# A change to a kernel

A Trainium2 kernel in raw Bass. Each change is traced through the code before it is run; then its result is given, and at the end why.

## The inputs

From the reference program:

~~~python
D_MODEL = 1024
BATCH = 1
SEQ = 512
DEPTH = 1
NSA_HEADS = 16
NSA_KV_GROUPS = 4
NSA_Q_PER_GROUP = NSA_HEADS // NSA_KV_GROUPS
NSA_HEAD_DIM = 64
CMP_BLOCK = 32
CMP_STRIDE = 16
CMP_HIDDEN = 4 * NSA_HEAD_DIM
SEL_BLOCK = 64
SEL_TOPK = 8
WINDOW = 512
Q_BLOCK = 64
SSM_D_INNER = 2 * D_MODEL
SSM_HEAD_DIM = 64
SSM_HEADS = SSM_D_INNER // SSM_HEAD_DIM
SSM_GROUPS = 4
SSM_STATE = 128
SSM_CONV = 4
SSM_CHUNK = 128
FFN_HIDDEN = 2816
FFN_CONV = 3
Q_W = NSA_HEADS * NSA_HEAD_DIM
KV_W = NSA_KV_GROUPS * NSA_HEAD_DIM
NSA_GATE_W = 3 * NSA_HEADS
SSM_BC_W = SSM_GROUPS * SSM_STATE
SSM_XBC_W = SSM_D_INNER + 2 * SSM_BC_W
IN_SIZES = (Q_W, KV_W, KV_W, KV_W, KV_W, KV_W, KV_W, NSA_GATE_W, SSM_D_INNER, SSM_XBC_W, SSM_HEADS, D_MODEL, D_MODEL)
IN_W = Q_W + 6 * KV_W + NSA_GATE_W + SSM_D_INNER + SSM_XBC_W + SSM_HEADS + 2 * D_MODEL
EPS = 1e-6
NEG_INF = -1e30
kernel_name = 'hybrid_nsa_ssd_convglu_block'
~~~

The reference program's inputs, by name, type and shape:

~~~text
x: float32 [1, 512, 1024]
norm1_w: float32 [1, 1024]
w_in: float32 [1, 1024, 9808]
nsa_q_gain: float32 [1, 64]
nsa_k_gain: float32 [1, 3, 64]
cmp_pe_k: float32 [1, 32, 64]
cmp_pe_v: float32 [1, 32, 64]
cmp_wk1: float32 [1, 2048, 256]
cmp_wk2: float32 [1, 256, 64]
cmp_wv1: float32 [1, 2048, 256]
cmp_wv2: float32 [1, 256, 64]
ssm_conv_w: float32 [1, 4, 3072]
ssm_conv_b: float32 [1, 3072]
ssm_dt_bias: float32 [1, 32]
ssm_a_log: float32 [1, 32]
ssm_d: float32 [1, 32]
ssm_norm_w: float32 [1, 2048]
w_proj_a: float32 [1, 1024, 1024]
w_proj_b: float32 [1, 2048, 1024]
w_out: float32 [1, 1024, 1024]
norm2_w: float32 [1, 1024]
ffn_w_up: float32 [1, 1024, 5632]
ffn_conv_w: float32 [1, 3, 5632]
ffn_conv_b: float32 [1, 5632]
ffn_w_down: float32 [1, 2816, 1024]
~~~

## The kernel

This version passes the check below. Parts that the changes do not touch are left out, as marked.

~~~python
from contextlib import ExitStack
import concourse.bass as bass
from concourse import mybir
F32 = mybir.dt.float32
F32R = mybir.dt.float32r
I32 = mybir.dt.int32
ALU = mybir.AluOpType
ACT = mybir.ActivationFunctionType
AX = mybir.AxisListType
ds = bass.ds
P = 128
T = 512
NT = T // P
D = 1024
KD = D // P
G = 4
R = 4
DH = 64
NH = G * R
NC = (T - 32) // 16 + 1
SH = 32
SE = SH // G
SD = 2048
# ... lines 24 to 27 left out
C_Q, C_KC, C_VC, C_KS, C_VS, C_KW, C_VW = 0, 1024, 1280, 1536, 1792, 2048, 2304
C_GATE, C_Z, C_X = 2560, 2608, 4656
C_B, C_C = C_X + SD, C_X + SD + 512
C_DT, C_GA, C_GB = 7728, 7760, 8784
# ... lines 32 to 48 stand in the diff
    def value(self):
        return self.base + self.k if self.i is None else self.i * self.per + (self.base + self.k)
    def done(self, ins):
        ins.then_inc(self.sem, 1)
        self.k += 1
    def fence(self):
        self.eng.wait_ge(self.sem, self.value())
    def loop(self, i, per):
        self.base, self.k, self.i, self.per = self.base + self.k, 0, i, per
    def end(self, trips):
        assert self.k == self.per, (self.k, self.per)
        self.base, self.k, self.i = self.base + trips * self.per, 0, None
# ... lines 61 to 63 left out
def program(nc, io, out, spill):
    with ExitStack() as ctx:
        def sb(name, shape, dt=F32, c=ctx):
            return c.enter_context(nc.sbuf_tensor(name, shape, dt))
# ... lines 68 to 78 left out
        newton = [sb(f"newton{i}", [P, 32]) for i in range(4)]
        hstage = [sb(f"hstage{i}", [P, T]) for i in range(2)]
# ... lines 81 to 86 stand in the diff
        negdist = sb("negdist", [P, T], c=ph1)
        cmask = sb("cmask", [P, T], c=ph1)
        negdist_c = sb("negdist_c", [P, NT, NC], c=ph1)
# ... lines 90 to 98 left out
        vc_all = sb("vc_all", [NC, G, DH], c=ph1)
# ... lines 100 to 109 left out
        hid = sb("hid", [P, 4, G * NC], c=pre)
        kv_c = sb("kv_c", [NC, 2, G, DH], c=pre)
# ... lines 112 to 118 stand in the diff
        tokn = [sb(f"tokn{i}", [P, NT, P], c=ph1) for i in range(2)]
# ... lines 120 to 129 stand in the diff
        negmx = [sb(f"negmx{i}", [P, NT], c=ph1) for i in range(2)]
# ... lines 131 to 135 left out
        ysp = [[sb(f"y{h}{i}", [P, T], F32R, ph1) for h in ("hi", "lo")] for i in range(2)]
# ... lines 137 to 145 left out
        piece_b = sb("piece_b", [P, 2 * WID], c=ph1)
# ... lines 147 to 153 stand in the diff
        CBm = piece_b[:, 4 * T:5 * T].rearrange("p (c n) -> p c n", c=NT)
        zs = piece_c[:, :].rearrange("p (c t) -> p c t", c=NT)
# ... lines 156 to 168 stand in the diff
        otok = [sb(f"otok{i}", [P, NT, P], c=ph3) for i in range(2)]
        otile = [sb(f"otile{i}", [P, NT, P], c=ph3) for i in range(2)]
        u_rw = sb("u_raw", [P, 2 * T], c=ph3)
# ... lines 172 to 178 stand in the diff
        tb = [bank("t0"), bank("t1")]
        s0, s1, s2, ob = bank("s0"), bank("s1"), bank("s2"), bank("ob")
        w_loaded = [sem("w_loaded0"), sem("w_loaded1")]
        w_hi, w_lo, mm_done, g_rel = sem("w_hi"), sem("w_lo"), sem("mm_done"), sem("g_rel")
# ... lines 183 to 185 left out
        t_fill, t_rel = sem("t_fill"), sem("t_rel")
# ... lines 187 to 191 left out
        dec_ready, hid_ready, kc_ready, gates_ready = (sem(n) for n in (
            "dec_ready", "hid_ready", "kc_ready", "gates_ready"))
        tokn_ready, gcopy_ready = sem("tokn_ready"), sem("gcopy_ready")
        s_fill, s_rel, c_sub, c_exp, pc_ready = (sem(n) for n in (
# ... lines 196 to 205 left out
        ya_loaded, yb_loaded, xr_loaded = sem("ya_loaded"), sem("yb_loaded"), sem("xr_loaded")
        mrg_ready, m_hi, m_lo = sem("mrg_ready"), sem("m_hi"), sem("m_lo")
        x1_ready, o_ready = sem("x1_ready"), sem("o_ready")
# ... lines 209 to 219 stand in the diff
        @block.sync
        def _(sp):
            def load(u, slot, parts):
                if not isinstance(u, int) or u >= 2:
                    if isinstance(u, int):
                        sp.wait_ge(w_lo, u - 1)
                    else:
                        wait_alone(sp, w_lo, u - 1, sp_passed)
                for dst, src in parts:
                    sp.dma_start(dst, src).then_inc(w_loaded[slot], 16)
            def halves(slot, w, kt=8):
                v = w.rearrange("(k p) n -> p k n", p=P)
                h = kt // 2
                return [(wraw[slot][:, 0:h, :], v[:, 0:h, :]), (wraw[slot][:, h:kt, :], v[:, h:kt, :])]
            def sides(slot, w, m, v, n):
                return [(wraw[slot][:, :, 0:m], w.rearrange("(k p) n -> p k n", p=P)),
                        (wraw[slot][:, :, m:m + n], v.rearrange("(k p) n -> p k n", p=P))]
            x_v = io["x"][0].rearrange("(i p) d -> p i d", p=P)
            for i in range(NT):
                sp.dma_start(xt[:, i, :], x_v[:, i, :]).then_inc(x_loaded, 16)
            load(0, 0, sides(0, w_in_cols(C_GATE, 48), 48, w_in_cols(C_DT, 80), 80))
            load(1, 1, halves(1, w_in_cols(C_KC)))
            for q, name in enumerate(("cmp_wk1", "cmp_wv1")):
                sp.dma_start(cw1[q][:, :, :], io[name][0].rearrange("(k p) n -> p k n", p=P)).then_inc(c_loaded, 16)
            for q, name in enumerate(("cmp_wk2", "cmp_wv2")):
# ... lines 245 to 289 stand in the diff
            out_unit(0, 0)
            out_unit(1, 1)
            sp.wait_ge(bar[1], 3)
            for i in range(NT):
                sp.dma_start(xres[:, i, :], x_v[:, i, :]).then_inc(xr_loaded, 16)
# ... lines 295 to 297 left out
            with sp.Fori(0, FB) as j:
                for q in range(2):
                    slot = (U_UP + q) % 2
                    load(j * 2 + (U_UP + q), slot, halves(slot, io["ffn_w_up"][0, :, ds(j * P + F * q, P)]))
            with sp.Fori(0, KD // 2) as m2:
                for j in range(2):
                    for q in range(3):
                        slot = (U_DN + 3 * j + q) % 2
# ... lines 306 to 343 left out
        def _(pe):
# ... lines 345 to 347 left out
            def transposes(tau, par, pieces):
                fill(tau)
                for dst, src in pieces:
                    n = src.shape[0]
                    last = nc.tensor.transpose(dst, src, ident[0:n, 0:n])
                last.then_inc(t_fill, 1)
            def gemm(B, par, units, movs):
                pe.wait_ge(g_rel, B - 1) if (not isinstance(B, int) or B >= 2) else None
                total = sum(n for _, _, n in units)
                k = 0
                for u, slot, n in units:
                    pe.wait_ge(w_lo, u + 1)
                    for kk in range(n):
                        hi, lo = movs[0][:, k, :], movs[1][:, k, :]
                        w, wl = whi[slot][:, kk, :], wlo[slot][:, kk, :]
                        nc.tensor.matmul(gb[par][:, :], w, hi, start=k == 0, stop=False)
                        nc.tensor.matmul(gb[par][:, :], w, lo, start=False, stop=False)
                        ins = nc.tensor.matmul(gb[par][:, :], wl, hi, start=False, stop=k == total - 1)
                        k += 1
                    ins.then_inc(mm_done, 1)
            def pre_gemm(b):
                gemm(b, b % 2, [(b, b % 2, 8)], hT)
# ... lines 370 to 380 left out
            pe.wait_ge(g_rel, 1)
# ... lines 382 to 384 left out
            for q in range(2):
                for m in range(2):
                    for k in range(16):
                        ins = nc.tensor.matmul(tb[0][:, 2 * q + m:2 * q + m + 1], cw1[q][:, k, P * m:P * (m + 1)],
# ... lines 389 to 395 stand in the diff
            for q in range(2):
                for m in range(2):
                    for k in range(16):
                        o = (2 * q + m) * G * NC
                        ins = nc.tensor.matmul(tb[1][:, o:o + G * NC].rearrange("p (g c) -> p g c", g=G),
# ... lines 401 to 406 stand in the diff
                for gg in range(G):
                    for m in range(2):
                        o = (q * G + gg) * DH
# ... lines 410 to 421 stand in the diff
                ins = nc.tensor.transpose(tb[0][:, 32 * gg:32 * gg + NC],
                                          kdup[:, gg, :, :].rearrange("p a d -> p (a d)"), ident[0:NC, 0:NC])
            ins.then_inc(t_fill, 1)
            pe.drain().then_inc(bar[2], 1)
            with pe.Fori(0, G) as g:
                def T_(k):
                    return g * TG + (TP + k), (TP + k) % 2
# ... lines 429 to 449 stand in the diff
                    transposes(tau, par, [(tb[par][:, P * i:P * (i + 1)], tokn[b % 2][:, i, :]) for i in range(NT)])
                pe.wait_ge(t_rel, g * TG + (TP + K_BACK + 4))
                pe.wait_ge(gcopy_ready, g + 1)
# ... lines 453 to 474 left out
                for n in range(8):
# ... lines 476 to 488 stand in the diff
                        transposes(tau, par, [(tb[par][:, P * (i - j):P * (i - j + 1)],
                                               prob[n % 2][:, off[i] + P * j:off[i] + P * (j + 1)])
                                              for i in range(j, NT)])
# ... lines 492 to 507 stand in the diff
                        tau, par = T_(K_XZ + 2 * c + q)
                        transposes(tau, par, [(tb[par][:, P * b:P * (b + 1)], src[:, b, P * c:P * (c + 1)])
# ... lines 510 to 528 left out
                pe.wait_ge(t_rel, g * TG + (TP + K_BT + 2))
                for c in range(3):
                    tau, par = T_(K_ST + c)
# ... lines 532 to 537 stand in the diff
                    yb = (ob, s0)[c % 2]
# ... lines 539 to 550 left out
                    if k % 2 == 1 and k < 7:
                        cc = c + 1
                        tau, par = T_(K_YO + c)
                        pe.wait_ge(state_ready, g * 3 + cc)
# ... lines 555 to 560 stand in the diff
                    transposes(tau, par, [(tb[par][:, P * c:P * (c + 1)], zs[:, c, P * b:P * (b + 1)])
                                          for c in range(NT)])
# ... lines 563 to 586 stand in the diff
                transposes(tau, par, [(tb[par][:, P * i:P * (i + 1)], src[:, P * i:P * (i + 1)]) for i in range(NT)])
            pe.wait_ge(m_lo, KD)
# ... lines 589 to 609 left out
        def _(act):
            seq = Count(act, act_seq)
            def hi(u, slot):
                if not isinstance(u, int) or u >= 2:
                    act.wait_ge(mm_done, u - 1)
                act.wait_ge(w_loaded[slot], 16 * u + (32 if slot == 0 else 16))
                nc.scalar.activation(whi[slot][:, :, :], wraw[slot][:, :, :], ACT.Copy).then_inc(w_hi, 1)
# ... lines 617 to 667 left out
            def stack_tokens(b):
                act.wait_ge(mm_done, b + 1)
                q, blk = (b - 1) // 2, (b - 1) % 2
                src = gb[b % 2]
# ... lines 672 to 684 left out
            nc.scalar.activation(spt[0][:, :, :], tb[1][:, :].rearrange("p (i n) -> p i n", i=NT)[:, :, 48:80],
                                 ACT.Copy).then_inc(t_rel, 1)
            t_wait(10)
            nc.scalar.activation(pebias[:, :], tb[0][:, 0:4], ACT.Copy).then_inc(t_rel, 1)
# ... lines 689 to 698 stand in the diff
                ins = nc.scalar.activation(hid[:, q, :], tb[1][:, q * G * NC:(q + 1) * G * NC], ACT.Silu,
                                           bias=pebias[:, q:q + 1])
# ... lines 701 to 710 stand in the diff
            act.drain().then_inc(bar[2], 1)
            act.wait_ge(bar[2], 3)
            for i in range(2):
                act.sem_inc(st_done[i], 32)
            with act.Fori(0, G) as g:
                seq.loop(g, ACT_GRP)
                def T_(k):
                    return g * TG + (TP + k), (TP + k) % 2
                def took(b):
                    u = g * GROUP_BLOCKS + (U_GRP + b)
                    hi(u + 2, (U_GRP + b) % 2)
                    return gb[(B_GRP + b) % 2]
                def evac_tok(b):
                    tau, par = T_(K_TOK + b)
# ... lines 725 to 732 stand in the diff
                    if q >= 2:
                        act.wait_ge(conv_done, g * 6 + (q - 1))
                    nc.scalar.activation(xraw[q % 2][:, :], src[:, :], ACT.Copy).then_inc(g_rel, 1)
# ... lines 736 to 757 stand in the diff
                def spill_hi(e, buf, make):
# ... lines 759 to 761 left out
                    nc.scalar.activation(ysp[buf][0][:, :], ycopy[:, :], ACT.Copy).then_inc(y_hi, 1)
# ... lines 763 to 766 left out
                for n in range(8):
# ... lines 768 to 773 left out
                    if n == 4:
# ... lines 775 to 787 stand in the diff
# ... lines 788 to 790 left out
                        nc.scalar.activation(pT[:, offT[j]:offT[j] + w], tb[par][:, 0:w], ACT.Copy).then_inc(t_rel, 1)
# ... lines 792 to 797 stand in the diff
                    nc.scalar.activation(Xt[:, c, :], tb[par][:, :], ACT.Copy).then_inc(t_rel, 1)
                    t_wait(tau + 1)
                    nc.scalar.activation(zs[:, c, :], tb[1 - par][:, :], ACT.Silu).then_inc(t_rel, 1)
# ... lines 801 to 806 left out
                def seg_e(k):
# ... lines 808 to 810 left out
                    nc.scalar.activation(Ldec[k % 2][:, :, :].rearrange("p h n -> p (h n)"), (s1, s2)[k % 2][:, :],
                                         ACT.Exp).then_inc(seg_exp, 1)
                seg_e(0)
                seg_e(1)
                for c in range(3):
                    tau, par = T_(K_ST + c)
# ... lines 817 to 822 stand in the diff
                    if k % 2 == 1 and k < 7:
                        tau, par = T_(K_YO + k // 2)
                        t_wait(tau)
                        nc.scalar.activation(yoff[:, k // 2, :], tb[par][:, :], ACT.Copy).then_inc(t_rel, 1)
                    if k >= 3 and k % 2 == 1:
# ... lines 828 to 830 left out
# ... lines 831 to 839 stand in the diff
                    t_wait(tau)
                    nc.scalar.activation(ycopy[:, :], tb[par][:, :], ACT.Copy,
                                         scale=pcol[:, 2, ds(g * 4 + (SN + b), 1)]).then_inc(t_rel, 1)
                    e = 2 + b
                    act.wait_ge(st_done[b % 2], g * 96 + 32 * (e // 2 + 1))
                    act.wait_ge(t_rel, tau + 1)
                    nc.scalar.activation(ysp[b % 2][0][:, :], ycopy[:, :], ACT.Copy).then_inc(y_hi, 1)
                    spill_out(e, b % 2, g * 4 + (8 + b))
# ... lines 848 to 877 stand in the diff
                for j in range(2):
                    hi(m2 * 2 + (U_OUT + j + 2), (U_OUT + j) % 2)
                    nc.scalar.activation(ochan[j][:, :], gb[(B_OUT + j) % 2][:, :], ACT.Copy).then_inc(g_rel, 1)
                for j in range(2):
# ... lines 882 to 884 left out
                    nc.scalar.activation(otok[j][:, :, :].rearrange("p i n -> p (i n)"), tb[par][:, :], ACT.Copy).then_inc(t_rel, 1)
# ... lines 886 to 925 left out
        def _(dve):
# ... lines 927 to 1008 left out
# ... lines 1009 to 1014 stand in the diff
                    dve.wait_ge(t_rel, g * TG + (TP + k + 1))
# ... lines 1016 to 1023 left out
                for b in range(4):
                    rs = rstd[:, 8 * b:8 * b + 8].rearrange("p (i a) -> p i a", i=NT)
                    src = tok[:, b, :, :].rearrange("p i (a d) -> p i a d", a=2)
# ... lines 1027 to 1033 left out
                    else:
                        for a in range(2):
                            ins = V.tensor_tensor(tokn[b % 2][:, :, DH * a:DH * (a + 1)], src[:, :, a, :],
                                                  rs[:, :, a:a + 1].broadcast_to((P, NT, DH)), ALU.mult)
                            if a == 0:
# ... lines 1039 to 1045 stand in the diff
                def conv(q):
                    col = g * 4 + q if q < 4 else g + (16 if q == 4 else 20)
                    w = [pcol[:, 0, ds(col + (24 * s + CW), 1)] for s in range(4)]
                    x_, y_ = xraw[q % 2], xc[:, q, :]
                    dve.wait_ge(g_rel, g * GROUP_BLOCKS + (B_GRP + BX + q + 1))
# ... lines 1051 to 1063 left out
                seq.fence()
# ... lines 1065 to 1078 stand in the diff
                                ALU.subtract).then_inc(c_sub, 1)
# ... lines 1080 to 1118 left out
                def spill_lo(e, buf):
                    dve.wait_ge(y_hi, g * 6 + (e + 1))
                    V.tensor_tensor(ysp[buf][1][:, :], ycopy[:, :], ysp[buf][0][:, :].bitcast(F32),
                                    ALU.subtract).then_inc(y_lo, 1)
                for n in range(8):
                    scale(n)
                    if n % 2 == 1 and n < 7:
                        head_bias(n // 2 + 1)
                        seq.fence()
                    if n < 7:
# ... lines 1129 to 1135 stand in the diff
                def heads(ap):
# ... lines 1137 to 1197 left out
                    spill_lo(2 + b, b % 2)
# ... lines 1199 to 1223 stand in the diff
            dve.sem_inc(o_ready, 2)
            dve.sem_inc(u_conv, 2)
            dve.wait_ge(xr_loaded, 64)
            with dve.Fori(0, KD // 2) as m2:
                for j in range(2):
                    dve.wait_ge(t_rel, m2 * 2 + (T_OUT + j + 1))
                    cols = ds((m2 * 2 + j) * P, P)
# ... lines 1231 to 1240 left out
            with dve.Fori(0, FB) as j:
# ... lines 1242 to 1258 left out
                sl = lambda t: t[:, ds(j, 1), :].rearrange("p a t -> p (a t)")
# ... lines 1260 to 1278 left out
    arrays, io = {}, {}
# ... lines 1280 to 1282 left out
        io[name] = nc.dram_tensor(f"in_{name}", a.shape, mybir.dt.from_np(a.dtype), kind="ExternalInput").ap()
    out = nc.dram_tensor("out", (1, T, D), F32, kind="ExternalOutput").ap()
    spill = nc.dram_tensor("spill", (2, 24, P, T), F32, kind="Internal").ap()
# ... lines 1286 to 1288 left out
~~~

## The check

Each version is built for the chip and then run in the instruction-level simulator with its race detector on. The run must end, and the outputs must be finite and agree with the reference within bounds. A version can fail by a data race, a semaphore race, a deadlock, NaN or inf, wrong values, a read of memory that it has not written, or a refusal by the build. The simulator fills memory that was never written with NaN and refuses most reads of bytes that still belong to an earlier tile.

## Change 1, to the kernel above

~~~diff
--- before.py
+++ after.py
@@ -32,17 +32,19 @@
 CW, CB_, QG, KG = 0, 96, 120, 121
 FW01, PEK, PEV = 0, 88, 104
 FW2, FBI, N1, N2, SN = 0, 44, 88, 96, 104
-PRE_BLOCKS = 5
+PRE_BLOCKS = 9
 GROUP_BLOCKS = 14
+GATE_BLOCKS = 2 * KD
 U_GRP = B_GRP = PRE_BLOCKS
-U_MRG = B_MRG = PRE_BLOCKS + G * GROUP_BLOCKS
-U_OUT, B_OUT = U_MRG + 5 * KD, B_MRG + 4 * KD
+U_GAT = B_GAT = PRE_BLOCKS + G * GROUP_BLOCKS
+U_MRG = B_MRG = U_GAT + GATE_BLOCKS - 4
+U_OUT, B_OUT = U_MRG + 3 * KD, B_MRG + 2 * KD
 U_UP, B_UP = U_OUT + KD, B_OUT + KD
 U_DN, B_DN = U_UP + 2 * FB, B_UP + 2 * FB
 UNITS = U_DN + 3 * KD
-BQA, BQB, BKS, BKW, BX, BB, BC, BZ = 0, 1, 2, 3, 4, 8, 9, 10
+BX, BB, BC, BZ, BF = 0, 4, 5, 6, 10
 ACT_GRP = 2
-DVE_GRP = 138
+DVE_GRP = 141
 class Count:
     def __init__(self, eng, sem):
         self.eng, self.sem, self.base, self.k, self.i, self.per = eng, sem, 0, 0, None, 0
@@ -81,6 +83,7 @@
         ph12 = ExitStack()
         hT = [sb("hT_hi", [P, KD, T], F32R, ph12), sb("hT_lo", [P, KD, T], F32R, ph12)]
         ph1 = ExitStack()
+        chan = sb("chan", [P, 4, T], c=ph1)
         tri_le = sb("tri_le", [P, P], c=ph1)
         gt = sb("strict_gt", [P, P], c=ph1)
         ones = sb("ones", [P, P], c=ph1)
@@ -112,7 +115,6 @@
         sq_c = sb("sq_c", [NC, G, DH], c=pre)
         kdup = sb("kdup", [NC, G, 2, DH], c=pre)
         pre.close()
-        chan = [sb(f"chan{i}", [P, T], c=ph1) for i in range(2)]
         tok = sb("tok", [P, 4, NT, P], c=ph1)
         sq = sb("sq", [P, NT, P], c=ph1)
         ss = sb("ss", [P, 4, 8], c=ph1)
@@ -120,10 +122,10 @@
         qT = [sb(f"qT{i}", [P, T], c=ph1) for i in range(2)]
         kT = [sb(f"kT{i}", [P, T], c=ph1) for i in range(2)]
         kcg = sb("kcg", [P, NC], c=ph1)
-        vcg = sb("vcg", [NC, DH], c=ph1)
+        vcg = sb("vcg", [P, R, DH], c=ph1)
         hbias = [sb(f"hbias{i}", [P, T], c=ph1) for i in range(2)]
         cbias = sb("cbias", [P, NT, R, NC], c=ph1)
-        cs = sb("cs", [P, NT, R, NC], c=ph1)
+        cs = sb("cs", [P, NT, R, 32], c=ph1)
         cstat = sb("cstat", [P, 3, NT * R], c=ph1)
         WID = 1280
         off = {3: 0, 2: 512, 1: 896, 0: 1152}
@@ -147,7 +149,7 @@
         piece_c = sb("piece_c", [P, R * T], c=ph1)
         sneg = [piece_a[:, WID * i:WID * (i + 1)] for i in range(2)]
         prob = [piece_b[:, WID * i:WID * (i + 1)] for i in range(2)]
-        pcT = piece_c[0:NC, :].rearrange("p (r t) -> p r t", r=R)
+        pcT = piece_c[:, 0:T]
         xdt = piece_a[:, 0:NT * T].rearrange("p (c t) -> p c t", c=NT)
         xdt2 = piece_b[:, 0:3 * T].rearrange("p (c t) -> p c t", c=3)
         Bt = piece_b[:, 3 * T:4 * T].rearrange("p (c n) -> p c n", c=NT)
@@ -156,13 +158,14 @@
         Xt = tok[:, :, :, :].rearrange("p c a n -> p c (a n)")
         ph1.close()
         ph2 = ExitStack()
+        sg = sb("sg", [P, GATE_BLOCKS, T], c=ph2)
         yT = [sb("yT_hi", [P, 24, T], F32R, ph2), sb("yT_lo", [P, 24, T], F32R, ph2)]
-        mT = [sb("mT_hi", [P, KD, T], F32R, ph2), sb("mT_lo", [P, KD, T], F32R, ph2)]
-        sg = sb("sg", [P, 2, T], c=ph2)
+        mT = hT
         pj = sb("pj", [P, 2, T], c=ph2)
         ph2.close()
         ph12.close()
         ph3 = ExitStack()
+        h2T = [sb("h2T_hi", [P, KD, T], F32R, ph3), sb("h2T_lo", [P, KD, T], F32R, ph3)]
         x1 = sb("x1", [P, NT, D], c=ph3)
         xres = sb("xres", [P, NT, D], c=ph3)
         ochan = [sb(f"ochan{i}", [P, T], c=ph3) for i in range(2)]
@@ -172,7 +175,6 @@
         u_raw = [u_rw[:, T * i:T * (i + 1)] for i in range(2)]
         u_c = [sb(f"u_c{i}", [P, T], c=ph3) for i in range(2)]
         u_a = sb("u_a", [P, T], c=ph3)
-        h2T = [sb("h2T_hi", [P, KD, T], F32R, ph3), sb("h2T_lo", [P, KD, T], F32R, ph3)]
         aT = [sb("aT_hi", [P, FB, T], F32R, ph3), sb("aT_lo", [P, FB, T], F32R, ph3)]
         ph3.close()
         gb = [bank("g0"), bank("g1")]
@@ -209,11 +211,11 @@
         out_done = [sem("out_done0"), sem("out_done1")]
         silu_u, u_conv, a_ready, a_hi, a_lo = (sem(n) for n in (
             "silu_u", "u_conv", "a_ready", "a_hi", "a_lo"))
-        TP, TG = 15, 64
+        TP, TG = 15, 62
         T_OUT = TP + TG * G
         T_H2 = T_OUT + KD
         T_DN = T_H2 + KD
-        K_TOK, K_BACK, K_CMP, K_UNIT, K_XZ, K_BT, K_ST, K_YO, K_Y = 0, 4, 8, 12, 44, 52, 54, 57, 60
+        K_TOK, K_BACK, K_CMP, K_UNIT, K_XZ, K_BT, K_ST, K_YO, K_Y = 0, 4, 8, 10, 42, 50, 52, 55, 58
         block = ctx.enter_context(nc.Block())
         def w_in_cols(c, n=P):
             return io["w_in"][0, :, c:c + n] if isinstance(c, int) else io["w_in"][0, :, ds(c, n)]
@@ -245,45 +247,54 @@
                 sp.dma_start(cw2[q][:, :, :], io[name][0].rearrange("(k p) n -> p k n", p=P)).then_inc(c_loaded, 16)
             for b in range(2, 5):
                 load(b, b % 2, halves(b % 2, w_in_cols(C_KC + P * (b - 1))))
-            with sp.Fori(0, G) as g:
-                for b in range(GROUP_BLOCKS):
+            def qkv(u, slot, g, b):
+                if b < 2:
+                    return load(u, slot, halves(slot, w_in_cols(g * 256 + (C_Q + P * b))))
+                k, v = ((C_KS, C_VS), (C_KW, C_VW))[b - 2]
+                load(u, slot, sides(slot, w_in_cols(g * DH + k, DH), DH, w_in_cols(g * DH + v, DH), DH))
+            def group_loads(g):
+                for b in range(BF):
                     u, slot = g * GROUP_BLOCKS + (U_GRP + b), (U_GRP + b) % 2
-                    if b < 2:
-                        parts = halves(slot, w_in_cols(g * 256 + (C_Q + P * b)))
-                    elif b == BKS:
-                        parts = sides(slot, w_in_cols(g * DH + C_KS, DH), DH, w_in_cols(g * DH + C_VS, DH), DH)
-                    elif b == BKW:
-                        parts = sides(slot, w_in_cols(g * DH + C_KW, DH), DH, w_in_cols(g * DH + C_VW, DH), DH)
-                    elif b < BB:
-                        parts = halves(slot, w_in_cols(g * 512 + (C_X + P * (b - BX))))
-                    elif b == BB:
-                        parts = halves(slot, w_in_cols(g * P + C_B))
-                    elif b == BC:
-                        parts = halves(slot, w_in_cols(g * P + C_C))
+                    if b < BB:
+                        col = g * 512 + (C_X + P * (b - BX))
+                    elif b < BZ:
+                        col = g * P + (C_B if b == BB else C_C)
                     else:
-                        parts = halves(slot, w_in_cols(g * 512 + (C_Z + P * (b - BZ))))
-                    load(u, slot, parts)
-            def merge_units(m, j):
-                def cols(w, lo, hi):
-                    return w[0, lo:hi, ds(m * P, P)] if not isinstance(m, int) else w[0, lo:hi, m * P:(m + 1) * P]
-                srcs = [w_in_cols(m * P + C_GA), cols(io["w_proj_a"], 0, D), w_in_cols(m * P + C_GB),
-                        cols(io["w_proj_b"], 0, D), cols(io["w_proj_b"], D, 2 * D)]
-                return [(m * 5 + (U_MRG + q), (U_MRG + 5 * j + q) % 2, srcs[q]) for q in range(5)]
-            for u, slot, w in merge_units(0, 0)[:2]:
-                load(u, slot, halves(slot, w))
+                        col = g * 512 + (C_Z + P * (b - BZ))
+                    load(u, slot, halves(slot, w_in_cols(col)))
+            for b in range(4):
+                qkv(5 + b, (5 + b) % 2, 0, b)
+            with sp.Fori(0, G - 1) as g:
+                group_loads(g)
+                for b in range(4):
+                    qkv(g * GROUP_BLOCKS + (U_GRP + BF + b), (U_GRP + BF + b) % 2, g + 1, b)
+            group_loads(G - 1)
+            def gate_unit(s, par):
+                slot = (U_GAT - 4 + par) % 2
+                load(s + (U_GAT - 4), slot, halves(slot, w_in_cols(s * P + C_GA)))
+            for s in range(6):
+                gate_unit(s, s % 2)
             sp.wait_ge(bar[0], 3)
             for i in range(2):
                 sp.wait_ge(st_done[i], 32 * (3 * G + 1))
-            for q in range(2):
-                sp.dma_start(yT[q][:, 0:8, :].bitcast(F32), spill[q, 0:8].rearrange("k p t -> p k t")).then_inc(ya_loaded, 16)
-            for q in range(2):
-                sp.dma_start(yT[q][:, 8:24, :].bitcast(F32), spill[q, 8:24].rearrange("k p t -> p k t")).then_inc(yb_loaded, 16)
-            for u, slot, w in merge_units(0, 0)[2:] + merge_units(1, 1):
-                load(u, slot, halves(slot, w))
-            with sp.Fori(1, KD // 2) as m2:
+            def y_back(k0, n, loaded):
+                for q in range(2):
+                    sp.dma_start(yT[q][:, k0:k0 + n, :].bitcast(F32),
+                                 spill[q, k0:k0 + n].rearrange("k p t -> p k t")).then_inc(loaded, 16)
+            y_back(0, 4, ya_loaded)
+            for s in range(6, GATE_BLOCKS):
+                gate_unit(s, s % 2)
+                if s < 11:
+                    y_back(4 * (s - 5), 4, ya_loaded if s == 6 else yb_loaded)
+            def merge_unit(m, j, q):
+                w = (io["w_proj_a"], io["w_proj_b"], io["w_proj_b"])[q][0, D * (q // 2):D * (q // 2 + 1), :]
+                w = w[:, m * P:(m + 1) * P] if isinstance(m, int) else w[:, ds(m * P, P)]
+                slot = (U_MRG + 3 * j + q) % 2
+                load(m * 3 + (U_MRG + q), slot, halves(slot, w))
+            with sp.Fori(0, KD // 2) as m2:
                 for j in range(2):
-                    for u, slot, w in merge_units(m2 * 2 + j, j):
-                        load(u, slot, halves(slot, w))
+                    for q in range(3):
+                        merge_unit(m2 * 2 + j, j, q)
             def out_unit(m, j):
                 w = io["w_out"][0, :, ds(m * P, P)] if not isinstance(m, int) else io["w_out"][0, :, m * P:(m + 1) * P]
                 load(m + U_OUT, (U_OUT + j) % 2, halves((U_OUT + j) % 2, w))
@@ -389,7 +400,7 @@
                                                pcol[:, 1, (PEK, PEV)[q] + k:(PEK, PEV)[q] + k + 1],
                                                start=k == 0, stop=k == 15)
             ins.then_inc(t_fill, 1)
-            for b in range(2, 5):
+            for b in range(2, 6):
                 pre_gemm(b)
             pe.wait_ge(g_rel, 5)
             fill(11)
@@ -401,6 +412,7 @@
                                                cw1[q][:, k, P * m:P * (m + 1)],
                                                cst[q][:, :, 2 * k:2 * k + 16 * NC - 15:16], start=k == 0, stop=k == 15)
             ins.then_inc(t_fill, 1)
+            pre_gemm(6)
             pe.wait_ge(hid_ready, 4)
             fill(12)
             for q in range(2):
@@ -410,12 +422,14 @@
                         ins = nc.tensor.matmul(tb[0][0:NC, o:o + DH], hid[:, 2 * q + m, NC * gg:NC * (gg + 1)],
                                                cw2[q][:, m, :], start=m == 0, stop=m == 1)
             ins.then_inc(t_fill, 1)
+            pre_gemm(7)
             pe.wait_ge(adt_ready, 1)
             fill(13)
             for q, w in enumerate((tri_le, gt, ones)):
                 ins = nc.tensor.matmul(tb[1][:, P * q:P * (q + 1)].rearrange("p (i h) -> p i h", i=NT), w[:, :],
                                        adt[:, :, :], start=True, stop=True)
             ins.then_inc(t_fill, 1)
+            pre_gemm(8)
             pe.wait_ge(kc_ready, 1)
             fill(14)
             for gg in range(G):
@@ -429,21 +443,13 @@
                 def grp_gemm(b):
                     i = g * GROUP_BLOCKS + (U_GRP + b)
                     gemm(i, (B_GRP + b) % 2, [(i, (U_GRP + b) % 2, 8)], hT)
-                def to_tokens(b):
+                for b in range(4):
                     tau, par = T_(K_TOK + b)
-                    pe.wait_ge(g_rel, g * GROUP_BLOCKS + (B_GRP + b + 1))
-                    transposes(tau, par, [(tb[par][:, P * i:P * (i + 1)], chan[b % 2][:, P * i:P * (i + 1)])
+                    pe.wait_ge(g_rel, g * GROUP_BLOCKS + (B_GRP - 4 + b + 1))
+                    transposes(tau, par, [(tb[par][:, P * i:P * (i + 1)], chan[:, b, P * i:P * (i + 1)])
                                           for i in range(NT)])
-                for b in (0, 1):
-                    grp_gemm(b)
-                to_tokens(0)
-                grp_gemm(2)
-                to_tokens(1)
-                grp_gemm(3)
-                to_tokens(2)
-                to_tokens(3)
-                grp_gemm(4)
-                grp_gemm(5)
+                grp_gemm(BX)
+                grp_gemm(BX + 1)
                 for b in range(4):
                     tau, par = T_(K_BACK + b)
                     pe.wait_ge(tokn_ready, g * 4 + (b + 1))
@@ -476,13 +482,14 @@
                     r, br = n // 2, n % 2
                     if n < 7:
                         scores(n + 1)
-                    grp_gemm(6 + n)
+                    grp_gemm(BX + 2 + n)
                     if n == 0:
                         pe.wait_ge(pc_ready, g + 1)
-                        for rr in range(R):
-                            tau, par = T_(K_CMP + rr)
-                            transposes(tau, par, [(tb[par][0:NC, P * i:P * (i + 1)], cs[:, i, rr, :])
-                                                  for i in range(NT)])
+                        for q in range(2):
+                            tau, par = T_(K_CMP + q)
+                            transposes(tau, par, [(tb[par][:, P * i:P * (i + 1)],
+                                                   cs[:, 2 * q + i, :, :].rearrange("p r c -> p (r c)"))
+                                                  for i in range(2)])
                     pe.wait_ge(p_ready, g * 8 + (n + 1))
                     for j in range(NT):
                         tau, par = T_(K_UNIT + 4 * n + j)
@@ -492,16 +499,17 @@
                     orow = ob[DH * (r % 2):DH * (r % 2) + DH, :]
                     if br == 0:
                         if n == 0:
-                            pe.wait_ge(t_rel, g * TG + (TP + K_CMP + 4))
+                            pe.wait_ge(t_rel, g * TG + (TP + K_CMP + 2))
                         if r == 2:
                             pe.wait_ge(y_hi, g * 6 + 1)
-                        nc.tensor.matmul(orow, vcg[:, :], pcT[:, r, :], start=True, stop=False)
+                        nc.tensor.matmul(orow, vcg[:, r, :], pcT[:, :], start=True, stop=False)
                     for j in range(NT):
                         pe.wait_ge(t_rel, g * TG + (TP + K_UNIT + 4 * n + j + 1))
                         w = P * (NT - j)
                         ins = nc.tensor.matmul(orow[:, P * j:T], tok[:, 2 + br, j, DH:P], pT[:, offT[j]:offT[j] + w],
                                                start=False, stop=br == 1 and j == NT - 1)
                     ins.then_inc(pv_done, 1)
+                grp_gemm(BF)
                 pe.wait_ge(xc_ready, g + 1)
                 for c in range(NT):
                     for q, src in enumerate((xc, zchan)):
@@ -532,6 +540,7 @@
                     pe.wait_ge(xdt_ready, g * 4 + (c + 1))
                     fill(tau)
                     nc.tensor.matmul(tb[par][:, :], Bt[:, c, :], xdt2[:, c, :], start=True, stop=True).then_inc(t_fill, 1)
+                grp_gemm(BF + 1)
                 pe.wait_ge(xdt_ready, g * 4 + 4)
                 for k in range(8):
                     c = k // 2
@@ -555,6 +564,8 @@
                         fill(tau)
                         nc.tensor.matmul(tb[par][:, :], xc[:, 5, P * cc:P * (cc + 1)], state[:, cc - 1, :],
                                          start=True, stop=True).then_inc(t_fill, 1)
+                grp_gemm(BF + 2)
+                grp_gemm(BF + 3)
                 pe.wait_ge(yn_ready, g * 4 + 4)
                 for b in range(4):
                     tau, par = T_(K_Y + b)
@@ -563,24 +574,16 @@
             pe.drain().then_inc(bar[0], 1)
             ya = [y[:, 0:8, :] for y in yT]
             yb_ = [y[:, 8:24, :] for y in yT]
-            def merge(m, j):
-                def U(q):
-                    return (m * 5 + (U_MRG + q), (U_MRG + 5 * j + q) % 2, 8)
-                def B(q):
-                    return m * 4 + (B_MRG + q), (B_MRG + q) % 2
-                gemm(*B(0), [U(0)], hT)
-                if isinstance(m, int) and m == 0:
-                    pe.wait_ge(ya_loaded, 32)
-                gemm(*B(1), [U(1)], ya)
-                gemm(*B(2), [U(2)], hT)
-                if isinstance(m, int) and m == 0:
-                    pe.wait_ge(yb_loaded, 32)
-                gemm(*B(3), [U(3), U(4)], yb_)
-            merge(0, 0)
-            merge(1, 1)
-            with pe.Fori(1, KD // 2) as m2:
-                merge(m2 * 2, 0)
-                merge(m2 * 2 + 1, 1)
+            for b in range(GATE_BLOCKS - 4):
+                gemm(B_GAT + b, (B_GAT + b) % 2, [(U_GAT + b, (U_GAT + b) % 2, 8)], hT)
+            pe.wait_ge(ya_loaded, 64)
+            pe.wait_ge(yb_loaded, 128)
+            with pe.Fori(0, KD // 2) as m2:
+                for j in range(2):
+                    def U(q):
+                        return m2 * 6 + (U_MRG + 3 * j + q), (U_MRG + 3 * j + q) % 2, 8
+                    gemm(m2 * 4 + (B_MRG + 2 * j), B_MRG % 2, [U(0)], ya)
+                    gemm(m2 * 4 + (B_MRG + 2 * j + 1), (B_MRG + 1) % 2, [U(1), U(2)], yb_)
             pe.drain().then_inc(bar[1], 1)
             def back(src, tau, par, need):
                 pe.wait_ge(g_rel, need)
@@ -689,10 +692,14 @@
             for b in range(2, 5):
                 hi(b + 2, b % 2)
                 stack_tokens(b)
+            def first_chan(b):
+                hi(5 + b + 2, (5 + b) % 2)
+                nc.scalar.activation(chan[:, b, :], gb[(5 + b) % 2][:, :], ACT.Copy).then_inc(g_rel, 1)
             act.wait_ge(sp_in, 1)
             nc.scalar.activation(spt[1][:, :, :], spt[1][:, :, :], ACT.Exp).then_inc(sp_exp, 1)
             act.wait_ge(sp_u, 1)
             nc.scalar.activation(spt[3][:, :, :], spt[2][:, :, :], ACT.Ln).then_inc(sp_ln, 1)
+            first_chan(0)
             t_wait(11)
             act.wait_ge(t_rel, 11)
             for q in range(4):
@@ -701,10 +708,13 @@
                 ins.then_inc(hid_ready, 1)
             act.wait_ge(hid_ready, 4)
             act.sem_inc(t_rel, 1)
+            first_chan(1)
             t_wait(12)
             nc.scalar.activation(kv_c[:, :, :, :].rearrange("p q g d -> p (q g d)"), tb[0][0:NC, :], ACT.Copy).then_inc(t_rel, 1)
+            first_chan(2)
             t_wait(13)
             nc.scalar.activation(dec[:, :, :, :].rearrange("p q i h -> p (q i h)"), tb[1][:, 0:384], ACT.Exp).then_inc(t_rel, 1)
+            first_chan(3)
             t_wait(14)
             nc.scalar.activation(kcT[:, :, 0:NC], tb[0][:, 0:P].rearrange("p (g c) -> p g c", g=G)[:, :, 0:NC], ACT.Copy,
                                  scale=pcol[:, 0, KG:KG + 1]).then_inc(t_rel, 1)
@@ -725,8 +735,8 @@
                     t_wait(tau)
                     nc.scalar.activation(tok[:, b, :, :].rearrange("p i n -> p (i n)"), tb[par][:, :], ACT.Copy).then_inc(t_rel, 1)
                 def evac_chan(b):
-                    src = took(b)
-                    nc.scalar.activation(chan[b % 2][:, :], src[:, :], ACT.Copy).then_inc(g_rel, 1)
+                    src = took(BF + b)
+                    nc.scalar.activation(chan[:, b, :], src[:, :], ACT.Copy).then_inc(g_rel, 1)
                 def evac_x(b):
                     src = took(b)
                     q = b - BX
@@ -736,22 +746,17 @@
                 def evac_z(b):
                     src = took(b)
                     nc.scalar.activation(zchan[:, b - BZ, :], src[:, :], ACT.Copy).then_inc(g_rel, 1)
-                evac_chan(0)
-                evac_chan(1)
-                evac_tok(0)
-                evac_chan(2)
-                evac_tok(1)
-                evac_chan(3)
-                evac_tok(2)
-                evac_tok(3)
-                evac_x(4)
-                evac_x(5)
+                for b in range(4):
+                    evac_tok(b)
+                evac_x(BX)
+                evac_x(BX + 1)
                 for b, (dst, gain) in enumerate(((qT[0], QG), (qT[1], QG), (kT[0], KG + 1), (kT[1], KG + 2))):
                     tau, par = T_(K_BACK + b)
                     t_wait(tau)
                     nc.scalar.activation(dst[:, :], tb[par][:, :], ACT.Copy, scale=pcol[:, 0, gain:gain + 1]).then_inc(t_rel, 1)
                 act.wait_ge(c_sub, g + 1)
-                nc.scalar.activation(cs[:, :, :, :], cs[:, :, :, :], ACT.Exp).then_inc(c_exp, 1)
+                cs3 = cs[:, :, :, :].rearrange("p i r c -> p (i r) c")[:, :, 0:NC]
+                nc.scalar.activation(cs3, cs3, ACT.Exp).then_inc(c_exp, 1)
                 def o_copy(pair):
                     act.wait_ge(pv_done, g * 8 + (4 * pair + 4))
                     spill_hi(pair, pair, lambda: nc.scalar.activation(ycopy[:, :], ob[:, :], ACT.Copy))
@@ -775,13 +780,13 @@
                         o_copy(0)
                     if n == 5:
                         spill_out(0, 0, g * 2)
-                    b = 6 + n
+                    b = BX + 2 + n
                     (evac_x if b < BZ else evac_z)(b)
                     if n == 0:
-                        for r in range(R):
-                            tau, par = T_(K_CMP + r)
+                        for q in range(2):
+                            tau, par = T_(K_CMP + q)
                             t_wait(tau)
-                            nc.scalar.activation(pcT[:, r, :], tb[par][0:NC, :], ACT.Copy).then_inc(t_rel, 1)
+                            nc.scalar.activation(pcT[:, 256 * q:256 * (q + 1)], tb[par][:, 0:256], ACT.Copy).then_inc(t_rel, 1)
                     for j in range(NT):
                         tau, par = T_(K_UNIT + 4 * n + j)
                         w = P * (NT - j)
@@ -792,6 +797,7 @@
                 act.wait_ge(conv_done, g * 6 + 6)
                 nc.scalar.activation(xc[:, :, :], xc[:, :, :], ACT.Silu).then_inc(xc_ready, 1)
                 o_copy(1)
+                evac_chan(0)
                 for c in range(NT):
                     tau, par = T_(K_XZ + 2 * c)
                     t_wait(tau)
@@ -817,6 +823,7 @@
                     t_wait(tau)
                     dst = state[:, 0, :] if c == 0 else stc[:, c - 1, :]
                     nc.scalar.activation(dst, tb[par][:, :], ACT.Copy).then_inc(t_rel, 1)
+                evac_chan(1)
                 for k in range(8):
                     if k < 6:
                         seg_e(k + 2)
@@ -831,9 +838,11 @@
                         act.wait_ge(ysq_done, g * 4 + (c + 1))
                 act.wait_ge(yz_ready, g * 4 + 4)
                 nc.scalar.activation(ycopy[:, :], zs[:, 3, :], ACT.Square, accum_out=stat[:, 3:4]).then_inc(ysq_done, 1)
+                evac_chan(2)
                 act.wait_ge(yn_rstd, g + 1)
                 for c in range(NT):
                     nc.scalar.activation(zs[:, c, :], zs[:, c, :], ACT.Copy, scale=rstd[:, c:c + 1]).then_inc(yn_ready, 1)
+                evac_chan(3)
                 act.wait_ge(ysq_done, g * 4 + 4)
                 for b in range(4):
                     tau, par = T_(K_Y + b)
@@ -848,30 +857,26 @@
             seq.end(G)
             act.drain().then_inc(bar[0], 1)
             act.wait_ge(bar[0], 3)
-            def merge(m, j):
-                def took(q, B):
-                    hi(m * 5 + (U_MRG + q + 2), (U_MRG + 5 * j + q) % 2)
-                    return gb[(B_MRG + B) % 2]
-                first = isinstance(m, int) and m == 0
-                if not first:
-                    act.wait_ge(mrg_ready, m * 2)
-                src = took(0, 0)
-                nc.scalar.activation(sg[:, 0, :], src[:, :], ACT.Sigmoid).then_inc(g_rel, 1)
-                src = took(1, 1)
-                nc.scalar.activation(pj[:, 0, :], src[:, :], ACT.Copy).then_inc(g_rel, 1)
-                src = took(2, 2)
-                nc.scalar.activation(sg[:, 1, :], src[:, :], ACT.Sigmoid).then_inc(g_rel, 1)
-                took(3, 3)
-                src = took(4, 3)
-                nc.scalar.activation(pj[:, 1, :], src[:, :], ACT.Copy).then_inc(g_rel, 1)
-                act.wait_ge(mrg_ready, m * 2 + 2)
-                dst = mT[0][:, m, :] if isinstance(m, int) else mT[0][:, ds(m, 1), :].rearrange("p a t -> p (a t)")
-                nc.scalar.activation(dst, hstage[j][:, :], ACT.Copy).then_inc(m_hi, 1)
-            merge(0, 0)
-            merge(1, 1)
-            with act.Fori(1, KD // 2) as m2:
-                merge(m2 * 2, 0)
-                merge(m2 * 2 + 1, 1)
+            act.wait_ge(g_rel, B_GAT)
+            nc.scalar.activation(sg[:, 0:4, :], sg[:, 0:4, :], ACT.Sigmoid).then_inc(gates_ready, 1)
+            for s in range(4, GATE_BLOCKS):
+                u = U_GAT - 4 + s
+                hi(u + 2, u % 2)
+                nc.scalar.activation(sg[:, s, :], gb[u % 2][:, :], ACT.Sigmoid).then_inc(g_rel, 1)
+            with act.Fori(0, KD // 2) as m2:
+                for j in range(2):
+                    m = m2 * 2 + j
+                    def took(q):
+                        hi(m2 * 6 + (U_MRG + 3 * j + q + 2), (U_MRG + 3 * j + q) % 2)
+                    took(0)
+                    act.wait_ge(mrg_ready, m * 2 + 2)
+                    nc.scalar.activation(pj[:, 0, :], gb[B_MRG % 2][:, :], ACT.Copy).then_inc(g_rel, 1)
+                    took(1)
+                    took(2)
+                    nc.scalar.activation(pj[:, 1, :], gb[(B_MRG + 1) % 2][:, :], ACT.Copy).then_inc(g_rel, 1)
+                    act.wait_ge(mrg_ready, m * 2 + 4)
+                    nc.scalar.activation(mT[0][:, ds(m, 1), :].rearrange("p a t -> p (a t)"), hstage[j][:, :],
+                                         ACT.Copy).then_inc(m_hi, 1)
             act.drain().then_inc(bar[1], 1)
             act.wait_ge(bar[1], 3)
             with act.Fori(0, KD // 2) as m2:
@@ -1009,6 +1014,9 @@
             dve.wait_ge(bar[2], 3)
             dve.wait_ge(const_ready, CONSTS)
             dve.wait_ge(c_loaded, 80)
+            seq.done(V.memset(cs[:, :, :, :], 0.0))
+            seq.done(V.memset(vcg[:, :, :], 0.0))
+            seq.fence()
             with dve.Fori(0, G) as g:
                 seq.loop(g, DVE_GRP)
                 def rel(k):
@@ -1039,7 +1047,11 @@
                                 seq.done(ins)
                     ins.then_inc(tokn_ready, 1)
                 seq.done(V.tensor_copy(kcg[:, :], kcT[:, ds(g, 1), 0:NC].rearrange("p a c -> p (a c)")))
-                V.tensor_copy(vcg[:, :], vc_all[:, ds(g, 1), :].rearrange("p a c -> p (a c)")).then_inc(gcopy_ready, 1)
+                for r in range(R):
+                    ins = V.tensor_copy(vcg[32 * r:32 * r + NC, r, :], vc_all[:, ds(g, 1), :].rearrange("p a c -> p (a c)"))
+                    if r < R - 1:
+                        seq.done(ins)
+                ins.then_inc(gcopy_ready, 1)
                 def head_bias(r):
                     seq.done(V.scalar_tensor_tensor(hbias[r % 2][:, :], negdist[:, :], slopes[:, ds(g * R + r, 1)],
                                                     cmask[:, :], ALU.mult, ALU.add))
@@ -1065,14 +1077,14 @@
                 for par, bk in enumerate((s0, s1)):
                     dve.wait_ge(s_fill, g * 27 + (par + 1))
                     for i in range(NT):
-                        ins = V.tensor_tensor(cs[:, i, par:R:2, :], bk[:, 2 * NC * i:2 * NC * (i + 1)].rearrange(
+                        ins = V.tensor_tensor(cs[:, i, par:R:2, 0:NC], bk[:, 2 * NC * i:2 * NC * (i + 1)].rearrange(
                             "p (r c) -> p r c", r=2), cbias[:, i, par:R:2, :], ALU.add)
                         if i < NT - 1:
                             seq.done(ins)
                     ins.then_inc(s_rel, 1)
                 seq.fence()
                 dve.wait_ge(s_rel, g * 27 + 2)
-                cs3 = cs[:, :, :, :].rearrange("p i r c -> p (i r) c")
+                cs3 = cs[:, :, :, :].rearrange("p i r c -> p (i r) c")[:, :, 0:NC]
                 seq.done(V.tensor_reduce(cstat[:, 0, :], cs3, AX.X, ALU.max))
                 seq.fence()
                 V.tensor_tensor(cs3, cs3, cstat[:, 0, :].unsqueeze(2).broadcast_to((P, NT * R, NC)),
@@ -1129,7 +1141,7 @@
                         ttr(n + 1)
                     if n == 4:
                         spill_lo(0, 0)
-                    if 6 + n < BZ:
+                    if BX + 2 + n < BZ:
                         conv(2 + n)
                 def bc(ap, n=SE, w=DH):
                     return ap.unsqueeze(2).broadcast_to((P, n, w))
@@ -1199,25 +1211,24 @@
             seq.end(G)
             dve.drain().then_inc(bar[0], 1)
             dve.wait_ge(bar[0], 3)
-            def merge(m, j):
-                dve.wait_ge(g_rel, m * 4 + (B_MRG + 2))
-                V.tensor_tensor(pj[:, 0, :], pj[:, 0, :], sg[:, 0, :], ALU.mult).then_inc(mrg_ready, 1)
-                dve.wait_ge(g_rel, m * 4 + (B_MRG + 4))
-                seq.done(V.tensor_tensor(pj[:, 1, :], pj[:, 1, :], sg[:, 1, :], ALU.mult))
-                seq.fence()
-                dve.wait_ge(mrg_ready, m * 2 + 1)
-                V.tensor_tensor(hstage[j][:, :], pj[:, 0, :], pj[:, 1, :], ALU.add).then_inc(mrg_ready, 1)
-                dve.wait_ge(m_hi, m + 1)
-                sl = (lambda t: t[:, m, :]) if isinstance(m, int) else (
-                    lambda t: t[:, ds(m, 1), :].rearrange("p a t -> p (a t)"))
-                V.tensor_tensor(sl(mT[1]), hstage[j][:, :], sl(mT[0]).bitcast(F32), ALU.subtract).then_inc(m_lo, 1)
-            merge(0, 0)
-            merge(1, 1)
-            with dve.Fori(1, KD // 2) as m2:
-                seq.loop(m2 - 1, 2)
-                merge(m2 * 2, 0)
-                merge(m2 * 2 + 1, 1)
-            seq.end(KD // 2 - 1)
+            dve.sem_inc(mrg_ready, 2)
+            dve.wait_ge(gates_ready, 1)
+            with dve.Fori(0, KD // 2) as m2:
+                seq.loop(m2, 2)
+                for j in range(2):
+                    m = m2 * 2 + j
+                    def one(t, k):
+                        return t[:, ds(k, 1), :].rearrange("p a t -> p (a t)")
+                    dve.wait_ge(g_rel, m2 * 4 + (B_MRG + 2 * j + 1))
+                    V.tensor_tensor(pj[:, 0, :], pj[:, 0, :], one(sg, m), ALU.mult).then_inc(mrg_ready, 1)
+                    dve.wait_ge(g_rel, m2 * 4 + (B_MRG + 2 * j + 2))
+                    seq.done(V.tensor_tensor(pj[:, 1, :], pj[:, 1, :], one(sg, m + KD), ALU.mult))
+                    seq.fence()
+                    dve.wait_ge(mrg_ready, m * 2 + 3)
+                    V.tensor_tensor(hstage[j][:, :], pj[:, 0, :], pj[:, 1, :], ALU.add).then_inc(mrg_ready, 1)
+                    dve.wait_ge(m_hi, m + 1)
+                    V.tensor_tensor(one(mT[1], m), hstage[j][:, :], one(mT[0], m).bitcast(F32), ALU.subtract).then_inc(m_lo, 1)
+            seq.end(KD // 2)
             dve.drain().then_inc(bar[1], 1)
             dve.wait_ge(bar[1], 3)
             dve.sem_inc(x1_ready, 2)
~~~

### Trace

1. Hunks in order.
- Constants: PRE_BLOCKS 9, gate blocks 16, merge cut to 3 units, DVE_GRP 141.
- Allocation: `chan` becomes `[P, 4, T]` and leads ph1; `vcg`, `cs` and `pcT` are reshaped. `sg` `[P, 16, T]` leads ph2, `mT = hT`, `h2T` leads ph3.
- TG 62 and the K_ offsets.
- SP: q/k/v loads moved one group ahead, gate units, `y_back`, merge units.
- PE: pre gemms 5 to 8, token transposes from `chan`, packed compressed transposes, BF gemms, gate gemms, merge.
- ACT: `first_chan`, `evac_chan`, in-place sigmoid on `sg[:, 0:4, :]`, merge.
- DVE: two memsets, four `vcg` copies, `cs` slices, merge with `sem_inc(mrg_ready, 2)`.

2. Unit and block numbers. U_GRP = 9, U_GAT = 9 + 56 = 65, U_MRG = 65 + 12 = 77, U_OUT = 77 + 24 = 101. The old U_OUT was 5 + 56 + 40 = 101. B_OUT = 77 + 16 = 93, and the old one was 61 + 32 = 93. The later phases keep their numbers.

3. SP order. Units 5 to 8 carry q/k/v of group 0. Trip g loads g*14+9..18, then g*14+19..22 for g+1. After trip 2 and `group_loads(3)` the last unit is 60, and `gate_unit(0)` is 61. Six gate units reach 66 before the bar[0] wait. ACT's last hi in group 3 is `evac_chan(3)`: u = 64, hi(66). Does it need a load held behind bar[0]? No: unit 66 is s = 5, already issued. `y_back` gives ya 32 + 32 = 64 and yb 4 * 32 = 128, matching the PE waits.

4. Pre stage as a possible deadlock. PE: gemms 2..5, fill(11), gemm 6, fill(12), gemm 7, fill(13), gemm 8, fill(14). ACT: stack_tokens 2..4 with hi(4..6), `first_chan(0)` with hi(7) needing mm_done 6, which is gemm 5, before fill(11). `first_chan(1)` needs gemm 6, which waits g_rel 5 and w_lo 7, and hi(6) is issued. `first_chan(2)` needs gemm 7 after the hid work; `first_chan(3)` needs gemm 8 after adt_ready, and the dec copy comes first. No circular wait appears. The lo writer is among lines left out.

5. Group loop, g = 0. Tokens wait g_rel 6+b, which `first_chan(b)` gives. For g = 1 the wait is 20+b; releases are 9 + 10 = 19, then `evac_chan(0)` makes 20. PE runs gemm BF before XZ, BF+1 after ST, BF+2 and BF+3 after the k loop. ACT evacuates before XZ, after ST, after the last Square and after yn_ready. gemm BF+2 (i = 21) waits g_rel 20, which `evac_chan(0)` gave. gemm BF+3 waits 21, given before the k loop. Each producer precedes its waiter. Overwriting `chan` in the same group is safe because `evac_tok` has already waited for the transposes that read it.

6. t counts. 4 + 4 + 2 + 32 + 8 + 2 + 3 + 3 + 4 = 62 = TG; the offsets 8, 10, 42, 50, 52, 55, 58 agree, and parity is unchanged.

7. Packed compressed branch. `cs` is `[P, 4, 4, 32]`; one token tile viewed as (r c) is 128 columns, transposed to rows 32r + c. Row 32r + 31 is the zero from the memset, since subtraction and Exp use `[:, :, 0:NC]`. `vcg[:, r, :]` is zero outside rows 32r..32r+30, so the 128-row contraction leaves head r alone. `pcT` fills 256 columns per q, two token tiles each, as the transposes place them. The copies read partition 0 and write 32r, whole quadrants, with one input each. Three extra `seq.done` calls: 138 + 3 = 141. The lines that normalise `cs` are left out.

8. Is the release of `vcg` through only the last copy ordered? The Trainium skill (PSUM page) says the VectorE queue is strict FIFO and that engine-attached updates fire on completion. The last copy's increment therefore follows the three before it, as queue order on one engine.

9. mT over hT. ACT first writes `mT[0]` after hi(79), which waits mm_done 78, so all gate gemms have read hT. The merge gemms read only yT. `h2T` takes the same address in ph3; it normalises x1, which needs every out gemm. `x1` no longer lies under mT.

10. Merge. mrg_ready starts at 2; m = 0: ACT waits 2, DVE makes 3, waits 3, makes 4, ACT waits 4. m = 1: ACT waits 4, then 6. Last hi: 77 + 23 + 2 = 102 = U_OUT + 1, loaded by `out_unit(1, 1)` before bar[1]. `seq.loop(m2, 2)` counts one per j. `gates_ready` may have earlier users in lines left out; even if so, DVE's wait g_rel 78 comes from ACT copies queued behind the sigmoid.

11. The gate buffer. Which instruction writes `sg[:, 0:4, :]` before it is read? `nc.scalar.activation(sg[:, 0:4, :], sg[:, 0:4, :], ACT.Sigmoid)` reads it. ACT's other `sg` writes run over `range(4, GATE_BLOCKS)`, so they start at index 4. The data of gates 0 to 3 come from `evac_chan` in group 3, units 61 to 64, written as `chan[:, b, :]`. `chan` leads ph1 and `sg` leads ph2, both directly after hT, so the bytes coincide by address: 4 * 2048 bytes each. The values would be the right ones and `act.wait_ge(g_rel, B_GAT)` orders them. But `chan` is another tensor, closed by `ph1.close()`, and nothing has been written under the name `sg` there. The check refuses most reads of bytes that still belong to an earlier tile, and these bytes still hold `chan`.

12. The other overlays for the same question. `yT` is written by DMA, `sg` 4..15 by the sigmoid, `pj` by ACT, and `h2T` is written before its reads. `mT` is hT itself. `pcT` and `zs` are views of one `piece_c`. Only step 11 reads across two allocations.

13. Space: ph1 grows by about 4.8 KiB and the total cannot be formed; ph2 shrinks by 4 KiB.

14. Weighing. Counts, waits, operands and values close. The one read without a writer under its own name is the in-place sigmoid on `sg[:, 0:4, :]`, met on every schedule right after bar[0]. The forecast is a refused read there. The doubt is whether the ownership check sees two raw allocations at one address; if it does not, the version should pass.

Verdict before the run: it reads memory that it has not written, or goes out of bounds (chance of passing: 36 in 100).

### Result

The version read memory that it had not written, or went out of bounds.

~~~text
RuntimeError: Attempt to read data for sbuf tensor sg (id: 104) accessed memory that's potentially conflicting with
  - chan (line 69, 
~~~

## Trying a fix

Step 11 found this fault: the message, cut after chan's "(line 69, ", names `sg` (id 104) as reader and `chan` as holder. A repair must read gates 0 to 3 under the name that wrote them; changing the sigmoid's input alone supplies this without moving any tensor.

~~~diff
--- before.py
+++ after.py
@@ -859,5 +859,5 @@
             act.wait_ge(bar[0], 3)
             act.wait_ge(g_rel, B_GAT)
-            nc.scalar.activation(sg[:, 0:4, :], sg[:, 0:4, :], ACT.Sigmoid).then_inc(gates_ready, 1)
+            nc.scalar.activation(sg[:, 0:4, :], chan[:, :, :], ACT.Sigmoid).then_inc(gates_ready, 1)
             for s in range(4, GATE_BLOCKS):
                 u = U_GAT - 4 + s
~~~

The sigmoid now reads `chan`, whose last writes `act.wait_ge(g_rel, B_GAT)` covers, and its output gives those bytes to `sg` before VectorE reads them. No count, wait or space total changes. One risk is that input and output share addresses under two names, although each element replaces only itself. The other is the merge, which the stopped run never reached; its printed counts close, so passing is likely. Chance of passing: 80 in 100.

The patched version passed the check.

The run confirms that reading `chan` and writing `sg` removes the refusal, and that nothing hidden behind it fails the check; the patched version was not run on a chip. The patch only quiets the check: the sigmoid reads and writes the same addresses in the same order as before. It gives up nothing of the change. Allocating `chan` in `ph12`, with the patched sigmoid kept, would separate the addresses, for 8192 bytes per partition beside `sg`.

## Why change 1 failed

The rule comes from the stated check: most reads of bytes that still belong to an earlier tile are refused. In the first kernel each `sg` slice is written by a sigmoid before the multiply reads it, so nothing crossed names.

By the code only the checker objects: the address is the same, the wait for 65 releases includes the four `evac_chan` copies, and the bytes hold the intended gates. A chip was not run.

The trace in hindsight. The forecast was right. Step 11 decided it, and the result settles the doubt in step 14: the ownership check does see two raw allocations at one address. The patched version's pass bears out the forecast that this was the one obstacle.

Step 7 says the `vcg` copies write "whole quadrants". NC = (512 - 32) // 16 + 1 = 31, so each writes 31 of 32 partitions from 32r, as the same step's zero row 32r + 31 implies. Step 9's "no longer" does not hold of the first kernel: there `mT` stood behind `yT`, and `x1`, first in `ph3`, lay at the address of `hT`; it would have met `mT` only once `mT = hT`, which the move of `h2T` avoids.

Recounted and holding: units 60, 61 and 66, the sum 62, wait 20+b against 19 releases, 141, mrg_ready 2 to 6, last hi 102, growth of 4928 bytes.

Steps 4, 7 and 10 rested partly on left-out lines: the lo writer, the normalising of `cs`, earlier users of `gates_ready`.

To carry over. When a change hands data from one phase to the next by letting a new tensor fall on a closed tensor's address, check under which name the bytes were written: this simulator refuses most such reads even if address, order and values are right.
